# A change to a kernel

A Trainium2 kernel in raw Bass. Each change is traced through the code before it is run; then its result is given, and at the end why.

## The inputs

From the reference program:

~~~python
D_MODEL = 1024
BATCH = 1
SEQ = 256
DEPTH = 2
N_HEADS = 16
HEAD_DIM = D_MODEL // N_HEADS
CONV_WIDTH = 31
D_FF = ((8 * D_MODEL // 3) + 127) // 128 * 128
N_EXPERTS = 8
TOP_K = 2
Q_BLOCK = 128
EPS = 1e-6
N_A_LAYERS = (DEPTH + 1) // 2
N_B_LAYERS = DEPTH - N_A_LAYERS
N_DENSE = (DEPTH + 1) // 2
N_MOE = DEPTH // 2
FORGET_BIAS_MEAN = 2.0
DEPTH_2 = 1
HEAD_DIM_2 = 64
MIX_WIDTH = D_MODEL
ATT_HEADS = 8
GDN_HEADS = 8
ATT_WIDTH = ATT_HEADS * HEAD_DIM_2
GDN_WIDTH = GDN_HEADS * HEAD_DIM_2
MOBA_BLOCK = 256
MOBA_TOPK = 3
MOBA_QCHUNK = 32
GDN_CHUNK = 64
CONV_WIDTH_2 = 4
D_FF_2 = 4 * D_MODEL
REL_BUCKETS = 32
REL_MAX_EXACT = 16
REL_MAX_DIST = 128
IN_SIZES = [ATT_WIDTH, ATT_WIDTH, ATT_WIDTH, 3 * GDN_WIDTH, GDN_WIDTH, GDN_HEADS, GDN_HEADS]
IN_COLS = sum(IN_SIZES)
_drawn_inputs = setup_inputs
def setup_inputs(seed=0):
    out = dict(first_inputs(seed))
    for name, value in second_inputs(seed + 1).items():
        if name != "x":
            out[name + "_2"] = value
    return out
def setup_inputs(seed=0):
    import zlib
    import numpy as np
    out = dict(_drawn_inputs(seed))
    spreads = {}
    factors = {}
    for name, (base, spread) in spreads.items():
        noise = np.random.default_rng([zlib.crc32(name.encode()), seed]).standard_normal(out[name].shape)
        drawn = base * np.exp(spread * noise) if base else spread * noise
        out[name] = __import__('jax').numpy.asarray(drawn.astype(out[name].dtype))
    for name, factor in factors.items():
        out[name] = (out[name] * factor).astype(out[name].dtype)
    return out
~~~

## The kernel

This version passes the check below. Parts that the changes do not touch are left out, as marked.

~~~python
from contextlib import ExitStack
import numpy as np
import concourse.bass as bass
from concourse import mybir
F32 = mybir.dt.float32
I32 = mybir.dt.int32
F32R = mybir.dt.float32r
ALU = mybir.AluOpType
ACT = mybir.ActivationFunctionType
AX = mybir.AxisListType.X
P = 128
D = 1024
SEQ = 256
TT = SEQ // P
DC = D // P
EPS = 1e-6
NEG = -1e30
HEADS = 16
DH = 64
TAPS = 31
FF = 2816
FT = FF // P
EXPERTS = 8
ATT2 = 512
GH = 8
CHUNK = 64
# ... lines 27 to 29 left out
BUCKETS = 32
LEVELS = 6
# ... lines 32 to 34 left out
SLOTS = 6
UNIT = 4096
N_WIN, N_WOUT, N_FFN, N_Q, N_KV, N_O = 4, 2, 17, 2, 4, 2
NATIVE = N_WIN + N_WOUT
# ... lines 39 to 42 left out
HALF = UNIT // 2
HALVES = 33
PAIRED = 30
# ... lines 46 to 49 left out
CONST_NAMES = ["ident", "anti", "causal", "blockdecay", "before", "ones", "iota", "tri64", "all64"]
CONST = {n: i * P for i, n in enumerate(CONST_NAMES)}
LEVEL0 = len(CONST_NAMES) * P
IOTA8 = LEVEL0 + LEVELS * P
EPSCOL = IOTA8 + EXPERTS
HK = 384
N_CONST = EPSCOL + 1
VEC = {}
# ... lines 58 to 65 left out
R_RB, R_ALOG, R_DT, R_NORM = 0, 8, 16, 24
N_ROW = 24 + DH
# ... lines 68 to 84 left out
    for lv in range(LEVELS):
# ... lines 86 to 95 left out
    bias = np.zeros((BUCKETS, 2 * HK), np.float32)
# ... lines 97 to 102 left out
        self.full, self.free, self.uses, self.at, self.next = full, free, [0] * 8, {}, 0
    def add(self, name):
        b = self.next
        self.at[name] = (b, self.uses[b])
        self.uses[b] += 1
        self.next = (b + 1) % 8
    def add_at(self, name, b):
        self.at[name] = (b, self.uses[b])
# ... lines 111 to 118 left out
def build(nc, dr, out, dbg=None):
    with ExitStack() as ctx:
        def sb(name, cols, dt=F32):
            return ctx.enter_context(nc.sbuf_tensor(name, [P, cols], dt))
        sems = {}
        def S(name):
            if name not in sems:
                sems[name] = ctx.enter_context(nc.semaphore(name))
            return sems[name]
# ... lines 128 to 131 left out
        with nc.sbuf_tensor("ring", [P, SLOTS * UNIT], F32) as ring:
# ... lines 133 to 137 left out
        h_t, h_r = sb2("h_t", TT * D)
        ht_t, ht_r = sb2("ht_t", DC * SEQ)
        big, big_r = sb2("big", 8192)
        f1, f1_r = sb2("f1", 2048)
        f2, f2_r = sb2("f2", 2048)
        f3, f3_r = sb2("f3", 2048)
        g1 = sb("g1", 2048)
        gb = sb("gb", 2 * D)
        cst = sb("cst", N_CONST)
        vec = sb("vec", N_VEC)
        nar = sb("nar", N_NARROW)
        row = sb("row", N_ROW)
        ss = sb("ss", 16)
        mid, mid_r = sb2("mid", 512)
        nl = sb("nl", DC * (HEADS + 2 * GH), F32R)
        rt = sb("rt", 512)
        nit = sb("nit", 8, I32)
        ps = [ctx.enter_context(nc.psum_tensor(f"ps{b}", [P, 512], F32)) for b in range(8)]
        X = x_t[:, :].rearrange("p (t d) -> p t d", t=TT)
# ... lines 157 to 159 left out
        def C(name, n=P):
            return cst[:, CONST[name]:CONST[name] + n]
# ... lines 162 to 166 left out
        post = Banks(pre.full, pre.free)
# ... lines 168 to 194 left out
        for tt in range(TT):
# ... lines 196 to 209 left out
        post.uses = list(pre.uses)
# ... lines 211 to 214 left out
        for tt in range(TT):
# ... lines 216 to 223 left out
        for tt in range(TT):
            for j in range(3):
                post.add(("tm", tt, j))
        for tt in range(TT):
            post.add(("v2", tt))
        plan_attention(post, 1, GH)
        for tt in range(TT):
            for q in range(2):
# ... lines 232 to 251 stand in the diff
                post.add(("UW", tt, q))
        for c in range(3):
            post.add(("B", c))
            if c:
                post.add(("T", c))
# ... lines 257 to 266 stand in the diff
        plan_norm(post, 7)
        for i in range(FT2 // 2):
            post.add_at(("up", i), i % 4)
        for tt in range(TT):
            for c in range(2):
                post.add_at(("mlp", tt, c), 4 + 2 * tt + c)
        def opened(pe, B, name):
            b, k = B.at[name]
            if k:
                pe.wait_ge(B.free[b], k)
            return ps[b]
        def closed(B, name, ins):
            ins.then_inc(B.full[B.at[name][0]], 1)
        def filled(eng, B, name):
            b, k = B.at[name]
            eng.wait_ge(B.full[b], k + 1)
            return ps[b]
        def let_go(B, name, ins):
            b, k = B.at[name]
            ins.then_inc(B.free[b], 1)
            return B.free[b], k + 1
# ... lines 288 to 311 left out
        U = big[:, 0:DC * UPAD].rearrange("p (c s) -> p c s", c=DC)
# ... lines 313 to 327 left out
        KT = f1[:, :].rearrange("p (c s) -> p c s", s=SEQ)
# ... lines 329 to 342 left out
        GS = big[:, 6912:6913]
        CP = big[:, 6920:6924]
        POSI = rt[:, 0:24].rearrange("p (t i) -> p t i", t=TT)
        GATI = rt[:, 24:48].rearrange("p (t i) -> p t i", t=TT)
        UP2 = SEQ + TAPS2 - 1
        GU_ = big[:, 0:12 * UP2].rearrange("p (c s) -> p c s", c=12)
# ... lines 349 to 355 left out
        ZS = f2[:, 1024:2048].rearrange("p (t n) -> p t n", t=TT)
        QDT = f1[0:DH, :].rearrange("p (h s) -> p h s", s=SEQ)
        ATG = g1[:, :].rearrange("p (t h s) -> p t h s", t=TT, h=GH)
        SPARE = ring[:, 4 * UNIT:SLOTS * UNIT]
# ... lines 360 to 368 stand in the diff
        KN = [TM[:, tt, 1, :] for tt in range(TT)]
        UW = h_t[:, :].rearrange("p (t h n) -> p t h n", t=TT, n=2 * DH)
        def states(a):
            return a.rearrange("p (h v) -> p h v", v=DH)
        GI = [None] + [states(big[0:DH, 3072 + 512 * k:3584 + 512 * k]) for k in range(2)]
        TR = [None] + [states(big[0:DH, 512 * k:512 * (k + 1)]) for k in range(2)]
        ST = [None] + [states(big[0:DH, 1024 + 512 * k:1536 + 512 * k]) for k in range(3)]
        BU = [None, states(big[0:DH, 2560:3072]), states(big[0:DH, 6144:6656])]
        OG = big[:, 4096:5120].rearrange("p (t n) -> p t n", t=TT)
        OSQ = big[:, 5120:6144].rearrange("p (t n) -> p t n", t=TT)
        M2 = h_t[:, :].rearrange("p (t d) -> p t d", t=TT)
        BETA = mid[:, 0:16].rearrange("p (t h) -> p t h", t=TT)
        GLOG = mid[:, 16:32].rearrange("p (t h) -> p t h", t=TT)
        GC = mid[:, 32:48].rearrange("p (t h) -> p t h", t=TT)
        NGC = mid[:, 48:64].rearrange("p (t h) -> p t h", t=TT)
        EG = mid[:, 64:80].rearrange("p (t h) -> p t h", t=TT)
        EGL = mid[:, 80:96].rearrange("p (t h) -> p t h", t=TT)
# ... lines 386 to 392 stand in the diff
        def pre_unit(h):
            if h < FFN_HALVES:
                return NATIVE + h // 2, h % 2
            return NATIVE + N_FFN + (h - FFN_HALVES) // 2, (h - FFN_HALVES) % 2
        todo = {"high_pre": 0, "low_pre": 0, "half_pre": 0, "high_post": 2, "low_post": 2, "half_post": 0}
# ... lines 398 to 402 left out
        def _(sp):
            sp.dma_start(X, dr["x"].rearrange("(t p) d -> p t d", p=P)).then_inc(S("ld_x"), 16)
            sp.dma_start(cst[:, :], dr["const"]).then_inc(S("ld_const"), 16)
            sp.dma_start(vec[:, :], dr["vec"]).then_inc(S("ld_vec"), 16)
            sp.dma_start(nar[:, :], dr["narrow"]).then_inc(S("ld_narrow"), 16)
            sp.dma_start(row[:, :], dr["rows"].partition_broadcast(P)).then_inc(S("ld_row"), 16)
            sp.dma_start(gb[:, 0:D], dr["gains"][0, :].partition_broadcast(P)).then_inc(S("ld_gb0"), 16)
            sp.dma_start(gb[:, D:2 * D], dr["gains"][1, :].partition_broadcast(P)).then_inc(S("ld_gb1"), 16)
            sp.dma_start(g1[0:BUCKETS, 0:2 * HK], dr["bias"]).then_inc(S("ld_bias"), 16)
            ws = dr["ws"]
            for n in range(N_PRE):
# ... lines 414 to 421 left out
                cols = HALF if n == NATIVE + N_FFN - 1 else UNIT
                dst = slot(k) if n < NATIVE else raw[:, k * UNIT:(k + 1) * UNIT]
                sp.dma_start(dst[:, 0:cols], ws[n, :, 0:cols]).then_inc(S(f"ld_w{k}"), 16)
            def expert_units(i, e):
                for j in range(LOADS):
# ... lines 427 to 430 left out
                    at, cols = h % 2 * HALF, UNIT if h < PAIRED else HALF
# ... lines 432 to 460 left out
        def _(pool):
            nc.gpsimd.memset(U[:, :, 0:TAPS - 1], 0.0).then_inc(S("pad"), 1)
# ... lines 463 to 467 left out
            nc.gpsimd.memset(big[:, 0:HEADS * SEQ], 0.0).then_inc(S("pad"), 1)
            pool.wait_ge(S("att_done"), 1)
            nc.gpsimd.memset(PTX.bitcast(F32), 0.0).then_inc(S("pad"), 1)
            nc.gpsimd.memset(GS, 0.0).then_inc(S("pad"), 1)
            pool.wait_ge(S("experts_done"), 2)
            nc.gpsimd.memset(GU_[:, :, 0:TAPS2 - 1], 0.0).then_inc(S("pad"), 1)
            pool.wait_ge(S("hk_ready"), 1)
            nc.gpsimd.memset(g1[:, :], 0.0).then_inc(S("pad"), 1)
            pool.dma_start(dr["scratch"], f1[0:GH, 0:HK]).then_inc(S("hk_out"), 16)
            pool.wait_ge(S("hk_out"), 16)
# ... lines 478 to 483 stand in the diff
                nc.scalar.activation(H[:, tt, :], X[:, tt, :], ACT.Square, scale=D ** -0.5,
                                     accum_out=ss[:, tt:tt + 1]).then_inc(S("sumsq"), 1)
                act.wait_ge(S("sumsq"), 2 * order + tt + 1)
                if u == 0 and tt == 0:
                    act.wait_ge(S("ld_const"), 16)
                nc.scalar.activation(ss[:, 4 + tt:5 + tt], ss[:, tt:tt + 1], ACT.Sqrt,
                                     bias=cst[:, EPSCOL:EPSCOL + 1]).then_inc(S("root"), 1)
            if u in split_base:
                for j in range(4):
                    bank = filled(act, B, ("T", u, j))
                    for gname, pair in gains:
                        for c in range(2 * j, 2 * j + 2):
                            src = bank[:, (c % 2) * SEQ:(c % 2 + 1) * SEQ].rearrange("p (t s) -> p t s", t=TT)
                            nc.scalar.activation(pair.hi[:, c], src, ACT.Copy, scale=V(gname, c)).then_inc(S("ht_hi"), 1)
            elif gains:
                transposed(act, B, u, gains, 0)
        def transposed(eng, B, u, gains, half):
            for j in range(half, 4, 2):
                bank = filled(eng, B, ("T", u, j))
                for gname, dst in gains:
                    for c in range(2 * j, 2 * j + 2):
                        src = bank[:, (c % 2) * SEQ:(c % 2 + 1) * SEQ]
# ... lines 506 to 511 left out
                        ins.then_inc(S("ht_act" if half == 0 else "ht_dve"), 1)
                eng.wait_ge(S("ht_act" if half == 0 else "ht_dve"), ht_count[u] * 4 + (j // 2 + 1) * 2)
                eng.sem_inc(B.free[B.at[("T", u, j)][0]], 1)
        ht_count = {0: 0, 3: 1}
        split_base = {1: 0, 2: DC, 5: 3 * DC, 7: 4 * DC}
        def lows_dve(dve, B, u, gains):
            n = split_base[u]
            for j in range(4):
# ... lines 520 to 522 left out
                for gname, pair in gains:
                    for c in range(2 * j, 2 * j + 2):
                        src = bank[:, (c % 2) * SEQ:(c % 2 + 1) * SEQ].rearrange("p (t s) -> p t s", t=TT)
                        nc.vector.scalar_tensor_tensor(pair.lo[:, c], src, V(gname, c), pair.hi[:, c].bitcast(F32),
                                                       ALU.mult, ALU.subtract).then_inc(S("ht_lo"), 1)
            dve.wait_ge(S("ht_lo"), n)
            for j in range(4):
                dve.sem_inc(B.free[B.at[("T", u, j)][0]], 1)
# ... lines 531 to 559 left out
                        ins = nc.tensor.transpose(bank[:, o:o + P], H[:, tt, c * P:(c + 1) * P], C("ident"))
# ... lines 561 to 576 left out
        def queries_act(act, B, name, n):
            QZ = QZS[0 if B is pre else 1]
            bank = filled(act, B, (name, n))
            for i in range(2):
                src, head = bank[:, i * SEQ:(i + 1) * SEQ], 4 * n + 2 * i
# ... lines 582 to 600 left out
        def high_post(act):
            h = count("high_post")
            n, part = h // 2, h % 2
            act.wait_ge(S(f"ld_b{n % RAW}"), 16 * (n // RAW + (n % RAW > 0)))
            if h >= SPLIT:
                act.wait_ge(S("b_used"), h - SPLIT + 1)
            else:
                act.wait_ge(S("last_full"), 1)
            nc.scalar.activation(half_of(wh, h % SPLIT), half_of(raw, 2 * (n % RAW) + part), ACT.Copy).then_inc(S("b_high"), 1)
        def low_post(dve):
            h = count("low_post")
            n, part = h // 2, h % 2
            dve.wait_ge(S("b_high"), h + 1)
            nc.vector.tensor_tensor(half_of(wl, h % SPLIT), half_of(raw, 2 * (n % RAW) + part),
                                    half_of(wh, h % SPLIT).bitcast(F32), ALU.subtract).then_inc(S("b_split"), 1)
# ... lines 616 to 706 left out
        def item_output(act, i):
            act.wait_ge(S("e_used"), i * HALVES + SPLIT)
            act.wait_ge(S("e_miscfree"), i * 7 + 2)
            for c in range(2):
                nc.scalar.activation(YSH[:, c * 512:(c + 1) * 512], ps[4 + c][:, :], ACT.Copy,
                                     scale=GS).then_inc(S("e_ysh"), 1)
        def output_low(dve, i):
            for c in range(2):
                dve.wait_ge(S("e_ysh"), i * 2 + (c + 1))
                cols = slice(c * 512, (c + 1) * 512)
                nc.vector.scalar_tensor_tensor(YSL[:, cols], ps[4 + c][:, :], GS, YSH[:, cols].bitcast(F32),
                                               ALU.mult, ALU.subtract).then_inc(S("e_ys"), 1)
        def gathered(t, half):
            return t[:, 4 * half:4 * half + 4, :].rearrange("p c s -> p (c s)")
        def gather_act(act, misc, half, bank=ps[7]):
            act.wait_ge(S("e_misc"), misc)
            nc.scalar.activation(gathered(HTGH, half), bank[:, :], ACT.Copy).then_inc(S("e_hh"), 1)
        def gather_low(dve, n, half, bank=ps[7]):
            dve.wait_ge(S("e_hh"), n)
            nc.vector.tensor_tensor(gathered(HTGL, half), bank[:, :], gathered(HTGH, half).bitcast(F32),
                                    ALU.subtract).then_inc(S("e_miscfree"), 1)
        def mix_act(act, name):
            for tt in range(TT):
# ... lines 730 to 735 left out
                nc.scalar.activation(ss[:, 12:13], ss[:, 8 + 2 * tt:9 + 2 * tt], ACT.Identity,
                                     bias=ss[:, 9 + 2 * tt:10 + 2 * tt]).then_inc(S(name + "_sq"), 1)
                act.wait_ge(S(name + "_sq"), 3 * tt + 3)
                nc.scalar.activation(ss[:, 4 + tt:5 + tt], ss[:, 12:13], ACT.Sqrt,
                                     bias=cst[:, EPSCOL:EPSCOL + 1]).then_inc(S(name + "_root"), 1)
        def delta_act(act, ch):
            act.wait_ge(S("pad"), 5)
# ... lines 743 to 760 left out
            act.wait_ge(S("pad"), 6)
            for n in range(2):
                queries_act(act, post, "q2", n)
                high_post(act)
            act.wait_ge(S("ab_ready"), 1)
            ch(nc.scalar.activation(BETA, TMP[1], ACT.Exp, scale=-1.0))
            ch(nc.scalar.activation(TMP[2], TMP[0], ACT.Abs))
# ... lines 768 to 773 stand in the diff
            nc.scalar.activation(EGL, TMP[4], ACT.Exp).then_inc(S("eg"), 1)
            nc.scalar.activation(GLAST, GLAST, ACT.Exp).then_inc(S("eg"), 1)
            act.wait_ge(S("l2_ready"), 1)
            nc.scalar.activation(SC2, SC2, ACT.Sqrt).then_inc(S("l2_root"), 1)
        def scan_act(act, ch):
# ... lines 779 to 784 left out
            for tt in range(TT):
                for q in range(2):
# ... lines 787 to 792 left out
                    let_go(post, ("DT", tt, q), ins)
            for lv in range(1, LEVELS):
                for tt in range(TT):
                    for q in range(2):
# ... lines 797 to 802 stand in the diff
                let_go(post, ("UW", tt, 0), ins)
            for c, dst in ((0, ST[1]), (1, BU[1]), (2, BU[2])):
                bank = filled(act, post, ("B", c))
                ins = nc.scalar.activation(dst, states(bank[0:DH, :]), ACT.Copy)
                let_go(post, ("B", c), ins)
# ... lines 808 to 822 stand in the diff
                nc.scalar.activation(MG.hi[:, :, tt], bank[:, :].rearrange("p (c s) -> p c s", s=P), ACT.Copy).then_inc(S("mg_high"), 1)
            high_post(act)
            high_post(act)
        @block.scalar
        def _(act):
# ... lines 828 to 832 left out
            for i in range(DC):
# ... lines 834 to 840 left out
                for n in range(i * per, min((i + 1) * per, len(DIAG))):
                    w = VEC["w_dw"] + TAP_OF[n][1] * DC + TAP_OF[n][0]
                    nc.scalar.activation(DIAG[n], C("ident"), ACT.Copy, scale=vec[:, w:w + 1]).then_inc(S("diag"), 1)
            for i in CONV_PE:
# ... lines 845 to 848 left out
                act.sem_inc(S("conv_pe"), 1)
            for i in range(DC):
                act.wait_ge(S("centred"), i + 1)
                nc.scalar.activation(SQ[:, i, :], CV[:, i, :], ACT.Square).then_inc(S("squares"), 1)
            bank = filled(act, pre, ("var",))
            nc.scalar.activation(MUV, bank[:, 0:SEQ], ACT.Sqrt, scale=1.0 / D, bias=cst[:, EPSCOL:EPSCOL + 1]).then_inc(S("ln_root"), 1)
            act.wait_ge(S("ln_root"), 1)
            act.sem_inc(pre.free[pre.at[("var",)][0]], 1)
            for i in range(DC):
                act.wait_ge(S("ln_y"), i + 1)
                nc.scalar.activation(HT[:, i, :], CV[:, i, :], ACT.Silu, scale=V("ln_g", i),
                                     bias=V("ln_b", i)).then_inc(S("silu_y"), 1)
            act.wait_ge(S("ld_narrow"), 16)
            nc.scalar.activation(NH, nar[:, 0:WR], ACT.Copy).then_inc(S("nar_high"), 1)
# ... lines 863 to 868 left out
            act.wait_ge(S("pad"), 2)
# ... lines 870 to 876 left out
            ins = nc.scalar.activation(FA[0:HEADS, 0, :], bank[0:HEADS, 0:SEQ], ACT.Identity,
                                       bias=V("b_f", 0)[0:HEADS, :])
# ... lines 879 to 961 left out
        def attention_dve(dve, ch, B, a, heads, base, beside=None):
# ... lines 963 to 1064 left out
        def select(dve, dst, i, ahead, done, gate_of):
            if gate_of is None:
                cols = POSI[:, :, 0]
            else:
# ... lines 1069 to 1071 left out
                if ahead == 0:
                    nc.vector.tensor_copy(rt[:, 400:402].unsqueeze(2), GATI[:, :, bass.ds(at, 1)]).then_inc(S("e_cp"), 1)
                dve.wait_ge(S("e_cp"), i * 3 + (1 if ahead else 3))
                cols = CP[:, base:base + 2]
# ... lines 1076 to 1078 left out
        def mix_dve(dve, ch, name, gbn, done):
            dve.wait_ge(S(f"ld_gb{gbn}"), 48 - 16 * gbn)
            for tt in range(TT):
# ... lines 1082 to 1088 left out
                for c in range(2):
                    b, k = post.at[(name, tt, c)]
                    dve.wait_ge(post.free[b], k + 1)
                    dst = X[:, tt, c * 512:(c + 1) * 512]
                    ch(nc.vector.tensor_tensor(dst, dst, M2[:, tt, c * 512:(c + 1) * 512], ALU.add))
                dve.sem_inc(S(done), 1)
        def heads(a):
            return a.rearrange("p t (h d) -> p t h d", d=DH)
        def per_head(a, tt=None):
            if tt is None:
                return a.unsqueeze(3).to_broadcast([P, TT, GH, DH])
            return a[:, tt, :].unsqueeze(2).to_broadcast([P, GH, DH])
        def delta_dve(dve, ch):
            for n in range(12):
                b, k = post.at[("g", n // 2)]
                dve.wait_ge(post.free[b], k + 1)
                if n % 2 == 0:
                    low_post(dve)
                for t in range(TAPS2):
                    w = vec[:, VEC["conv2"] + t * 12 + n:VEC["conv2"] + t * 12 + n + 1]
                    src = GU_[:, n, t:t + SEQ]
# ... lines 1110 to 1124 left out
            dve.sem_inc(S("ab_ready"), 1)
            low_post(dve)
            low_post(dve)
            dve.wait_ge(S("ab_exp"), 1)
            ch(nc.vector.tensor_scalar(BETA, BETA, 1.0, None, ALU.add))
            ch(nc.vector.reciprocal(BETA, BETA))
            ch(nc.vector.scalar_tensor_tensor(TMP[2], TMP[0], 0.0, TMP[2], ALU.max, ALU.add))
# ... lines 1132 to 1137 stand in the diff
                if n == 0:
                    low_post(dve)
            bank = filled(dve, post, ("gcum",))
            v = bank[:, 0:32].rearrange("p (j t n) -> p j t n", j=2, t=TT)
            ch(nc.vector.tensor_copy(GC, v[:, 0]))
            dve.sem_inc(S("gcum_ready"), 1)
# ... lines 1144 to 1149 stand in the diff
            dve.wait_ge(s, k)
            dve.sem_inc(post.free[post.at[("gcum",)][0]], 1)
            dve.sem_inc(S("gc_ready"), 1)
            for tt in range(TT):
# ... lines 1154 to 1162 left out
            dve.sem_inc(S("l2_ready"), 1)
# ... lines 1164 to 1171 left out
        def by_dim(a):
            return a.rearrange("p (h d) -> p h d", d=DH)
        def scaled(dve, ch, h):
# ... lines 1175 to 1186 left out
            else:
                ch.go(mul(VR[:, tt, :, DH:2 * DH], kb, EG))
                ch(mul(VR[:, tt, :, 0:DH], by_dim(TM[:, tt, 2, :]), BETA))
                dve.sem_inc(S("tm_ready"), 1)
        def scan_dve(dve, ch):
# ... lines 1192 to 1195 left out
            for tt in range(TT):
                for q in range(2):
                    for n in ("KBT", "QDT"):
                        bank = filled(dve, post, (n, tt, q))
                        src = bank[0:DH, :].rearrange("p (h s) -> p h s", s=P)
# ... lines 1201 to 1224 stand in the diff
            def masked(tt, lv):
# ... lines 1226 to 1235 stand in the diff
                    s, k = let_go(post, ("C0", tt, q), ins)
                    dve.wait_ge(s, k)
# ... lines 1238 to 1243 stand in the diff
                        b, k = post.at[("Z", tt, lv, 1)]
                        dve.wait_ge(post.full[b], k + 1)
                        masked(tt, lv + 1)
# ... lines 1247 to 1252 stand in the diff
                                dve.wait_ge(post.full[b], k + 1)
                            d = dst[:, q * 512:(q + 1) * 512]
                            ins = nc.vector.tensor_tensor(d, d, bank[:, :], ALU.subtract)
                            s, k = let_go(post, (n, tt, lv, q), ins)
                            dve.wait_ge(s, k)
                        dve.sem_inc(S(f"level{tt}"), 1)
# ... lines 1259 to 1262 left out
            dve.wait_ge(S("gi_ready"), 2)
# ... lines 1264 to 1267 left out
            for tt in range(TT):
                for q in range(2):
                    bank = filled(dve, post, ("QA", tt, q))
                    d = QDT[:, 4 * q:4 * q + 4, tt * P:(tt + 1) * P]
                    ins = nc.vector.tensor_tensor(d, d, bank[0:DH, :].rearrange("p (h s) -> p h s", s=P), ALU.subtract)
                    let_go(post, ("QA", tt, q), ins)
            for c in (1, 2):
                bank = filled(dve, post, ("ST", c))
                b, k = post.at[("B", c)]
# ... lines 1277 to 1302 stand in the diff
                dve.wait_ge(S("mg_high"), tt + 1)
                ins = nc.vector.tensor_tensor(MG.lo[:, :, tt], bank[:, :].rearrange("p (c s) -> p c s", s=P), MG.hi[:, :, tt].bitcast(F32),
                                              ALU.subtract)
                let_go(post, ("og", tt), ins)
            low_post(dve)
            low_post(dve)
        @block.vector
        def _(dve):
# ... lines 1311 to 1315 left out
            dve.wait_ge(S("pad"), 1)
            def glu(i):
                bank = filled(dve, pre, ("a", i))
                b, k = pre.at[("gate", i)]
                dve.wait_ge(pre.free[b], k + 1)
# ... lines 1321 to 1324 left out
                dve.sem_inc(S("glu"), 1)
            def taps(i, n=TAPS):
                for t in range(n):
                    acc = (CV, CVB)[t % 2][:, i, :]
                    src, w = U[:, i, t:t + SEQ], vec[:, VEC["w_dw"] + t * DC + i:VEC["w_dw"] + t * DC + i + 1]
# ... lines 1330 to 1339 left out
                if n < TAPS:
# ... lines 1341 to 1345 left out
                    dve.sem_inc(S("conv"), 1)
# ... lines 1347 to 1516 left out
        def _(pe):
# ... lines 1518 to 1733 left out
            nc.tensor.matmul(bank[:, 0:e8], C("before"), RT[:, 0, :], start=True, stop=True)
            nc.tensor.matmul(bank[:, e8:2 * e8], C("ones"), RT[:, 0, :], start=True, stop=False)
            nc.tensor.matmul(bank[:, e8:2 * e8], C("before"), RT[:, 1, :], start=False, stop=True)
# ... lines 1737 to 1761 left out
            with pe.Fori(0, n_items) as i:
# ... lines 1763 to 1802 left out
                def down_step(s, between=None):
                    n = 4 if s < 5 else 2
                    pe.wait_ge(S("e_at"), i * 6 + (s + 1))
                    for part in range(n // 2):
# ... lines 1807 to 1809 left out
                        for f in range(2):
                            t = 2 * part + f
                            for c in range(2):
                                cols = slice(c * 512, (c + 1) * 512)
# ... lines 1814 to 1901 left out
            for name in (("q2", 0), ("q2", 1), ("k2", 1)):
                b, k = post.at[name]
                pe.wait_ge(post.free[b], k + 1)
# ... lines 1905 to 1910 left out
            for tt in range(TT):
                for q in range(2):
                    for n, src in (("KT", KN[tt]), ("KBT", KB[:, tt, :]), ("QT", QN[tt]), ("QDT", QD[:, tt, :])):
                        bank = opened(pe, post, (n, tt, q))
# ... lines 1915 to 1945 stand in the diff
                    for q in range(2):
                        pe.wait_ge(S(f"level{tt}"), 2 * (lv - 1) + q + 1)
                        bank = opened(pe, post, ("Z", tt, lv, q))
                        for h in range(4 * q, 4 * q + 4):
                            ins = nc.tensor.matmul(bank[:, (h % 4) * P:(h % 4 + 1) * P], CI[tt][:, h * P:(h + 1) * P],
                                                   XI[tt][:, h * P:(h + 1) * P], start=True, stop=True)
                        closed(post, ("Z", tt, lv, q), ins)
                for tt in range(TT):
# ... lines 1954 to 1960 stand in the diff
                                lhs, rhs = (WI[tt], ZI[tt]) if n == "XZ" else (ZI[tt], WI[tt])
                                ins = nc.tensor.matmul(bank[:, (h % 4) * P:(h % 4 + 1) * P], lhs[:, sl], rhs[:, sl], start=True, stop=True)
                            closed(post, (n, tt, lv, q), ins)
            for tt in range(TT):
                for q in range(2):
                    pe.wait_ge(S(f"level{tt}"), 2 * (LEVELS - 1) + q + 1)
# ... lines 1967 to 1971 left out
            def evacuated(name):
                b, k = post.at[name]
                pe.wait_ge(post.free[b], k + 1)
            for c in range(3):
                tt, sl = c // 2, slice((c % 2) * CHUNK, (c % 2 + 1) * CHUNK)
# ... lines 1977 to 1990 left out
            for tt in range(TT):
                for q in range(2):
# ... lines 1993 to 1996 left out
                    closed(post, ("QA", tt, q), ins)
            def next_state(c):
                evacuated(("T", c))
                evacuated(("B", 0) if c == 1 else ("ST", c - 1))
                bank = opened(pe, post, ("ST", c))
# ... lines 2002 to 2025 stand in the diff
            for tt in range(TT):
                pe.wait_ge(S("og_ready"), tt + 1)
                bank = opened(pe, post, ("og", tt))
                for c in range(4):
                    ins = nc.tensor.transpose(bank[:, c * P:(c + 1) * P], OG[:, tt, c * P:(c + 1) * P], ident)
# ... lines 2031 to 2033 left out
            for tt in range(TT):
                b, k = post.at[("og", tt)]
                pe.wait_ge(post.free[b], k + 1)
# ... lines 2037 to 2048 left out
def lay_out(inp):
# ... lines 2050 to 2053 left out
        at = 0
# ... lines 2055 to 2091 left out
    for e in range(EXPERTS):
        g, u, d = (ktile(inp[k][0, e]) for k in ("moe_w_gate", "moe_w_up", "moe_w_down"))
        for s in range(6):
            sl = slice(512 * s, min(512 * (s + 1), FF))
# ... lines 2096 to 2115 left out
    def cols(name, a):
# ... lines 2117 to 2128 left out
    const, bias = shape_constants()
# ... lines 2130 to 2152 left out
~~~

## The check

Each version is built for the chip and then run in the instruction-level simulator with its race detector on. The run must end, and the outputs must be finite and agree with the reference within bounds. A version can fail by a data race, a semaphore race, a deadlock, NaN or inf, wrong values, a read of memory that it has not written, or a refusal by the build. The simulator fills memory that was never written with NaN and refuses most reads of bytes that still belong to an earlier tile.

## Change 1, to the kernel above

~~~diff
--- before.py
+++ after.py
@@ -232,20 +232,20 @@
                 for n in ("KT", "KBT", "QT", "QDT"):
                     post.add((n, tt, q))
         for tt in range(TT):
+            for n in ("DT", "KK"):
+                for q in range(2):
+                    post.add((n, tt, q))
+        for n, tt in (("C0", 0), ("QK", 0), ("QK", 1), ("C0", 1)):
             for q in range(2):
-                post.add(("DT", tt, q))
-                post.add(("KK", tt, q))
-                post.add(("QK", tt, q))
-        for tt in range(TT):
-            for q in range(2):
-                post.add(("C0", tt, q))
+                post.add((n, tt, q))
         for lv in range(1, LEVELS):
             for tt in range(TT):
                 for q in range(2):
                     post.add(("Z", tt, lv, q))
             for tt in range(TT):
                 for q in range(2):
-                    post.add(("XZ", tt, lv, q))
+                    if lv < LEVELS - 1:
+                        post.add(("XZ", tt, lv, q))
                     post.add(("ZW", tt, lv, q))
         for tt in range(TT):
             for q in range(2):
@@ -257,10 +257,10 @@
         for tt in range(TT):
             for q in range(2):
                 post.add(("QA", tt, q))
+        post.add(("o", 0))
         post.add(("ST", 1))
-        post.add(("o", 0))
+        post.add(("o", 1))
         post.add(("ST", 2))
-        post.add(("o", 1))
         plan_four(post, "mix")
         for tt in range(TT):
             post.add(("og", tt))
@@ -360,9 +360,9 @@
         MT = [big[:, 0:1024], SPARE[:, 0:1024]]
         XI = [big[:, 1024:2048], SPARE[:, 1024:2048]]
         WI = [big[:, 2048:3072], SPARE[:, 2048:3072]]
-        ZI = [big[:, 6144:7168], SPARE[:, 3072:4096]]
+        DTs = [big[:, 6144:7168], SPARE[:, 3072:4096]]
+        ZI = [h_t[:, 0:1024], h_t[:, 1024:2048]]
         CI = [big[:, 7168:8192], SPARE[:, 4096:5120]]
-        DTs = ZI
         KTt, KBTt, QTt = ([t[0:DH, at + k * 1024:at + (k + 1) * 1024].rearrange("p (h s) -> p h s", s=P)
                            for t, at in ((big, 3072), (SPARE, 5120))] for k in range(3))
         QN = [TM[:, tt, 0, :] for tt in range(TT)]
@@ -386,7 +386,9 @@
         SC2 = mid[:, 96:128].rearrange("p (j t h) -> p j t h", j=2, t=TT)
         GLAST = mid[:, 128:160].rearrange("p (c h) -> p c h", c=4)
         TMP = [mid[:, 160 + 16 * i:176 + 16 * i].rearrange("p (t h) -> p t h", t=TT) for i in range(5)]
+        GTP = mid[:, 240:240 + SEQ]
         GTR = mid[0:GH, 240:240 + SEQ]
+        IDR, BDR = nl[:, 0:P], nl[:, P:2 * P]
         def pre_last_half(n):
             u = n - NATIVE
             return min(2 * u + 1, FFN_HALVES - 1) if u < N_FFN else FFN_HALVES + 2 * (u - N_FFN) + 1
@@ -478,6 +480,8 @@
             for h in range(GH):
                 src = bass.AP(dr["scratch"].tensor, h * HK, [[1, P], [1, SEQ]])
                 pool.dma_start(HKBS[h // 4][:, h % 4, :], src).then_inc(S("hk_in"), 16)
+            filled(pool, post, ("ab",))
+            nc.gpsimd.memset(GTP, 0.0).then_inc(S("pad"), 1)
         def norm_act(act, B, u, ready, order, gains):
             for tt in range(TT):
                 act.wait_ge(S(ready), 16 if u == 0 else tt + 1)
@@ -768,6 +772,8 @@
             ch(nc.scalar.activation(TMP[2], TMP[2], ACT.Exp, scale=-1.0))
             ch(nc.scalar.activation(TMP[2], TMP[2], ACT.Ln, bias=1.0))
             nc.scalar.activation(TMP[3][:, 0, :], row[:, R_ALOG:R_ALOG + GH], ACT.Exp).then_inc(S("ab_exp"), 1)
+            nc.scalar.activation(IDR, C("ident"), ACT.Copy).then_inc(S("nar_high"), 1)
+            nc.scalar.activation(BDR, C("blockdecay"), ACT.Copy).then_inc(S("nar_high"), 1)
             high_post(act)
             act.wait_ge(S("gc_ready"), 1)
             nc.scalar.activation(EG, GC, ACT.Exp).then_inc(S("eg"), 1)
@@ -797,6 +803,8 @@
                         bank = filled(act, post, ("Z", tt, lv, q))
                         ins = nc.scalar.activation(ZI[tt][:, q * 512:(q + 1) * 512], bank[:, :], ACT.Copy)
                         let_go(post, ("Z", tt, lv, q), ins)
+            high_post(act)
+            high_post(act)
             for tt in range(TT):
                 bank = filled(act, post, ("UW", tt, 0))
                 ins = nc.scalar.activation(UW[:, tt, 0:4, :], bank[:, :].rearrange("p (h n) -> p h n", n=2 * DH), ACT.Copy)
@@ -808,15 +816,14 @@
             b, k = post.at[("UW", 1, 1)]
             act.wait_ge(post.full[b], k + 1)
             nc.scalar.activation(ht_r[:, 0:1024], f3[:, 0:1024], ACT.Copy).then_inc(S("ma_high"), 1)
-            high_post(act)
-            high_post(act)
             for tt in range(TT):
                 bank = filled(act, post, ("o", tt))
-                ins = nc.scalar.activation(OG[:, tt, :], bank[:, :], ACT.Copy)
-                let_go(post, ("o", tt), ins)
-            act.wait_ge(S("o_ms"), 1)
-            nc.scalar.activation(TMP[1], TMP[0], ACT.Sqrt).then_inc(S("o_root"), 1)
-            high_post(act)
+                nc.scalar.activation(OSQ[:, tt, :], bank[:, :], ACT.Square).then_inc(S("o_sq"), 1)
+                if tt == 0:
+                    high_post(act)
+                act.wait_ge(S("o_ms"), tt + 1)
+                nc.scalar.activation(TMP[1][:, tt, :], TMP[0][:, tt, :], ACT.Sqrt, scale=1.0 / DH,
+                                     bias=cst[:, EPSCOL:EPSCOL + 1]).then_inc(S("o_root"), 1)
             high_post(act)
             for tt in range(TT):
                 bank = filled(act, post, ("og", tt))
@@ -1132,6 +1139,11 @@
             ch(nc.vector.scalar_tensor_tensor(GLOG, TMP[2], -1.0, TMP[3][:, 0, :].unsqueeze(1).to_broadcast([P, TT, GH]),
                                               ALU.mult, ALU.mult))
             dve.sem_inc(S("glog"), 1)
+            for tt in range(TT):
+                b, k = post.at[("z", tt)]
+                dve.wait_ge(post.free[b], k + 1)
+            ch(nc.vector.tensor_tensor(heads(ZS), heads(ZS), row[:, R_NORM:R_NORM + DH].unsqueeze(1).unsqueeze(1).to_broadcast([P, TT, GH, DH]),
+                                       ALU.mult))
             dve.wait_ge(S("hk_out"), 16)
             for n in range(2):
                 keys_dve(dve, post, "k2", n)
@@ -1144,6 +1156,7 @@
             ch(nc.vector.tensor_scalar(NGC, GC, -1.0, None, ALU.mult))
             ch(nc.vector.tensor_tensor(TMP[4], v[:, 1], GC, ALU.subtract))
             bank2 = filled(dve, post, ("gT",))
+            dve.wait_ge(S("pad"), 7)
             ch(nc.vector.tensor_copy(GTR, bank2[0:GH, 0:SEQ]))
             ins = nc.vector.tensor_copy(GLAST, bank2[:, SEQ:SEQ + 32].rearrange("p (c h) -> p c h", c=4))
             s, k = let_go(post, ("gT",), ins)
@@ -1201,24 +1214,19 @@
                         d = KBTt[tt][:, 4 * q:4 * q + 4, :] if n == "KBT" else QDT[:, 4 * q:4 * q + 4, tt * P:(tt + 1) * P]
                         ins = nc.vector.tensor_copy(d, src)
                         let_go(post, (n, tt, q), ins)
-            for tt in range(TT):
+            def decayed(n, tt):
                 for q in range(2):
                     b, k = post.at[("DT", tt, q)]
                     dve.wait_ge(post.free[b], k + 1)
-                    bank = filled(dve, post, ("KK", tt, q))
+                    bank = filled(dve, post, (n, tt, q))
                     dt = DTs[tt][:, q * 512:(q + 1) * 512]
-                    ins = nc.vector.tensor_tensor(MT[tt][:, q * 512:(q + 1) * 512], bank[:, :], dt, ALU.mult)
-                    s, k = let_go(post, ("KK", tt, q), ins)
+                    if n == "KK":
+                        ins = nc.vector.tensor_tensor(MT[tt][:, q * 512:(q + 1) * 512], bank[:, :], dt, ALU.mult)
+                    else:
+                        ins = nc.vector.tensor_tensor(ATG[:, tt, 4 * q:4 * q + 4, :], bank[:, :].rearrange("p (h s) -> p h s", s=P),
+                                                      dt.rearrange("p (h s) -> p h s", s=P), ALU.mult)
+                    s, k = let_go(post, (n, tt, q), ins)
                     dve.wait_ge(s, k)
-                    bank = filled(dve, post, ("QK", tt, q))
-                    ins = nc.vector.tensor_tensor(ATG[:, tt, 4 * q:4 * q + 4, :], bank[:, :].rearrange("p (h s) -> p h s", s=P),
-                                                  dt.rearrange("p (h s) -> p h s", s=P), ALU.mult)
-                    s, k = let_go(post, ("QK", tt, q), ins)
-                    dve.wait_ge(s, k)
-            for c in (1, 2):
-                gl = GLAST[0:DH, c, :].unsqueeze(2).to_broadcast([DH, GH, DH])
-                unit = cst[0:DH, CONST["ident"]:CONST["ident"] + DH].unsqueeze(1).to_broadcast([DH, GH, DH])
-                nc.vector.tensor_tensor(GI[c], unit, gl, ALU.mult).then_inc(S("gi_ready"), 1)
             idb = C("ident").unsqueeze(1).to_broadcast([P, GH, P])
             def by_head(a):
                 return a.rearrange("p (h s) -> p h s", s=P)
@@ -1226,10 +1234,10 @@
                 m = cst[:, LEVEL0 + lv * P:LEVEL0 + (lv + 1) * P].unsqueeze(1).to_broadcast([P, GH, P])
                 ch(nc.vector.tensor_tensor(by_head(CI[tt]), by_head(MT[tt]), m, ALU.mult))
                 dve.sem_inc(S(f"ci_ready{tt}"), 1)
-            for tt in range(TT):
+            def begin(tt):
                 masked(tt, 0)
                 nc.vector.tensor_tensor(by_head(WI[tt]), idb, by_head(CI[tt]), ALU.subtract).then_inc(S(f"wi_first{tt}"), 1)
-            for tt in range(TT):
+            def inverse_of_pairs(tt):
                 for q in range(2):
                     bank = filled(dve, post, ("C0", tt, q))
                     ins = nc.vector.tensor_tensor(by_head(XI[tt])[:, 4 * q:4 * q + 4, :], idb[:, 0:4, :], by_head(bank[:, :]), ALU.subtract)
@@ -1238,6 +1246,18 @@
                 dve.wait_ge(S(f"wi_first{tt}"), 1)
                 dve.sem_inc(S(f"level{tt}"), 2)
                 masked(tt, 1)
+            decayed("KK", 0)
+            begin(0)
+            decayed("KK", 1)
+            inverse_of_pairs(0)
+            begin(1)
+            decayed("QK", 0)
+            inverse_of_pairs(1)
+            decayed("QK", 1)
+            for c in (1, 2):
+                gl = GLAST[0:DH, c, :].unsqueeze(2).to_broadcast([DH, GH, DH])
+                unit = cst[0:DH, CONST["ident"]:CONST["ident"] + DH].unsqueeze(1).to_broadcast([DH, GH, DH])
+                nc.vector.tensor_tensor(GI[c], unit, gl, ALU.mult).then_inc(S("gi_ready"), 1)
             for lv in range(1, LEVELS):
                 if lv < LEVELS - 1:
                     for tt in range(TT):
@@ -1247,6 +1267,8 @@
                 for tt in range(TT):
                     for q in range(2):
                         for n, dst in (("XZ", XI[tt]), ("ZW", WI[tt])):
+                            if n == "XZ" and lv == LEVELS - 1:
+                                continue
                             bank = filled(dve, post, (n, tt, lv, q))
                             if n == "XZ":
                                 b, k = post.at[("ZW", tt, lv, q)]
@@ -1277,26 +1299,24 @@
                 dve.wait_ge(post.free[b], k + 1)
                 ins = nc.vector.tensor_tensor(ST[c + 1], BU[c], states(bank[0:DH, :]), ALU.add)
                 let_go(post, ("ST", c), ins)
-            dve.wait_ge(S("ma_high"), 1)
-            nc.vector.tensor_tensor(ht_r[:, 1024:2048], f3[:, 0:1024], ht_r[:, 0:1024].bitcast(F32), ALU.subtract).then_inc(S("ma_low"), 1)
+                if c == 1:
+                    dve.wait_ge(S("ma_high"), 1)
+                    nc.vector.tensor_tensor(ht_r[:, 1024:2048], f3[:, 0:1024], ht_r[:, 0:1024].bitcast(F32),
+                                            ALU.subtract).then_inc(S("ma_low"), 1)
             low_post(dve)
             for tt in range(TT):
-                b, k = post.at[("o", tt)]
-                dve.wait_ge(post.free[b], k + 1)
-            ch(nc.vector.tensor_tensor(OSQ, OG, OG, ALU.mult))
-            ch(nc.vector.tensor_reduce(TMP[0], heads(OSQ), AX, ALU.add))
-            ch(nc.vector.tensor_scalar(TMP[0], TMP[0], 1.0 / DH, EPS, ALU.mult, ALU.add))
-            dve.sem_inc(S("o_ms"), 1)
-            low_post(dve)
-            dve.wait_ge(S("o_root"), 1)
-            ch(nc.vector.reciprocal(TMP[2], TMP[1]))
-            for tt in range(TT):
-                o3 = OG[:, tt, :].rearrange("p (h d) -> p h d", d=DH)
-                ch(nc.vector.tensor_tensor(o3, o3, per_head(TMP[2], tt), ALU.mult))
-                ch(nc.vector.tensor_tensor(o3, o3, row[:, R_NORM:R_NORM + DH].unsqueeze(1).to_broadcast([P, GH, DH]), ALU.mult))
+                dve.wait_ge(S("o_sq"), tt + 1)
+                ch(nc.vector.tensor_reduce(TMP[0][:, tt, :], by_dim(OSQ[:, tt, :]), AX, ALU.add))
+                dve.sem_inc(S("o_ms"), 1)
+                dve.wait_ge(S("o_root"), tt + 1)
+                ch(nc.vector.reciprocal(TMP[2][:, tt, :], TMP[1][:, tt, :]))
+                bank = ps[post.at[("o", tt)][0]]
+                ins = nc.vector.tensor_tensor(by_dim(OG[:, tt, :]), by_dim(bank[:, :]), per_head(TMP[2], tt), ALU.mult)
+                s, k = let_go(post, ("o", tt), ins)
+                dve.wait_ge(s, k)
                 ch(nc.vector.tensor_tensor(OG[:, tt, :], OG[:, tt, :], ZS[:, tt, :], ALU.mult))
                 dve.sem_inc(S("og_ready"), 1)
-            low_post(dve)
+                low_post(dve)
             low_post(dve)
             for tt in range(TT):
                 bank = filled(dve, post, ("og", tt))
@@ -1915,31 +1935,43 @@
                         for h in range(4):
                             ins = nc.tensor.transpose(bank[0:DH, h * P:(h + 1) * P], src[:, (4 * q + h) * DH:(4 * q + h + 1) * DH], ident)
                         closed(post, (n, tt, q), ins)
-            for tt in range(TT):
-                for n in ("KT", "KBT", "QT", "QDT"):
+            def transposed_out(tt, names):
+                for n in names:
                     b, k = post.at[(n, tt, 1)]
                     pe.wait_ge(post.free[b], k + 1)
+            def decays(tt):
                 for q in range(2):
                     bank = opened(pe, post, ("DT", tt, q))
+                    nc.tensor.matmul(bank[:, :].rearrange("p (h s) -> p h s", s=P), IDR, BDR.unsqueeze(1).to_broadcast([P, 4, P]),
+                                     start=True, stop=False)
                     for h in range(4):
-                        o = bank[:, h * P:(h + 1) * P]
-                        nc.tensor.matmul(o, ident[0:GH, 4 * q + h:4 * q + h + 1].to_broadcast([GH, P]), GTR[:, tt * P:(tt + 1) * P],
-                                         start=True, stop=False)
-                        ins = nc.tensor.matmul(o, ident, C("blockdecay"), start=False, stop=True)
+                        ins = nc.tensor.matmul(bank[:, h * P:(h + 1) * P], ident[:, 4 * q + h:4 * q + h + 1].to_broadcast([P, P]),
+                                               GTP[:, tt * P:(tt + 1) * P], start=False, stop=h == 3)
                     closed(post, ("DT", tt, q), ins)
-                    for n, src in (("KK", KBTt[tt]), ("QK", QTt[tt])):
-                        bank = opened(pe, post, (n, tt, q))
-                        for h in range(4):
-                            ins = nc.tensor.matmul(bank[:, h * P:(h + 1) * P], KTt[tt][:, 4 * q + h, :], src[:, 4 * q + h, :],
-                                                   start=True, stop=True)
-                        closed(post, (n, tt, q), ins)
-            for tt in range(TT):
+            def within(n, tt, src):
+                for q in range(2):
+                    bank = opened(pe, post, (n, tt, q))
+                    for h in range(4):
+                        ins = nc.tensor.matmul(bank[:, h * P:(h + 1) * P], KTt[tt][:, 4 * q + h, :], src[:, 4 * q + h, :],
+                                               start=True, stop=True)
+                    closed(post, (n, tt, q), ins)
+            def first_level(tt):
                 pe.wait_ge(S(f"ci_ready{tt}"), 1)
                 for q in range(2):
                     bank = opened(pe, post, ("C0", tt, q))
                     for h in range(4 * q, 4 * q + 4):
                         ins = nc.tensor.transpose(bank[:, (h % 4) * P:(h % 4 + 1) * P], CI[tt][:, h * P:(h + 1) * P], ident)
                     closed(post, ("C0", tt, q), ins)
+            pe.wait_ge(S("nar_high"), 3)
+            for tt in range(TT):
+                decays(tt)
+                transposed_out(tt, ("KT", "KBT"))
+                within("KK", tt, KBTt[tt])
+            first_level(0)
+            for tt in range(TT):
+                transposed_out(tt, ("QT", "QDT"))
+                within("QK", tt, QTt[tt])
+            first_level(1)
             for lv in range(1, LEVELS):
                 for tt in range(TT):
                     pe.wait_ge(S(f"ci_ready{tt}"), lv + 1)
@@ -1954,7 +1986,7 @@
                     for q in range(2):
                         b, k = post.at[("Z", tt, lv, q)]
                         pe.wait_ge(post.free[b], k + 1)
-                        for n in ("XZ", "ZW"):
+                        for n in ("XZ", "ZW") if lv < LEVELS - 1 else ("ZW",):
                             bank = opened(pe, post, (n, tt, lv, q))
                             for h in range(4 * q, 4 * q + 4):
                                 sl = slice(h * P, (h + 1) * P)
@@ -2002,24 +2034,27 @@
                 for h in range(GH):
                     ins = nc.tensor.matmul(bank[0:DH, h * DH:(h + 1) * DH], TR[c][:, h, :], ST[c][:, h, :], start=True, stop=True)
                 closed(post, ("ST", c), ins)
-            def outputs(tt):
+            def inside(tt):
+                bank = opened(pe, post, ("o", tt))
+                for h in range(GH):
+                    nc.tensor.matmul(bank[:, h * DH:(h + 1) * DH], ATG[:, tt, h, :], UW[:, tt, h, 0:DH], start=h == 0, stop=h == GH - 1)
+            def from_states(tt):
                 evacuated(("QA", tt, 0))
                 evacuated(("QA", tt, 1))
-                bank = opened(pe, post, ("o", tt))
-                for h in range(GH):
-                    cols = slice(h * DH, (h + 1) * DH)
-                    for half in range(2):
-                        c, sl = 2 * tt + half, slice(half * CHUNK, (half + 1) * CHUNK)
-                        ins = nc.tensor.matmul(bank[sl, cols], ATG[:, tt, h, sl], UW[:, tt, h, 0:DH], start=True, stop=c == 0)
-                        if c:
-                            ins = nc.tensor.matmul(bank[sl, cols], QDT[:, h, c * CHUNK:(c + 1) * CHUNK], ST[c][:, h, :],
-                                                   start=False, stop=True)
+                bank = ps[post.at[("o", tt)][0]]
+                for half in range(1 - tt, 2):
+                    c, sl = 2 * tt + half, slice(half * CHUNK, (half + 1) * CHUNK)
+                    for h in range(GH):
+                        ins = nc.tensor.matmul(bank[sl, h * DH:(h + 1) * DH], QDT[:, h, c * CHUNK:(c + 1) * CHUNK], ST[c][:, h, :],
+                                               start=False, stop=True, skip_group_check=True)
                 closed(post, ("o", tt), ins)
+            inside(0)
             next_state(1)
-            outputs(0)
+            inside(1)
             next_state(2)
+            from_states(0)
             evacuated(("ST", 2))
-            outputs(1)
+            from_states(1)
             pe.wait_ge(S("ma_low"), 1)
             for c in range(2):
                 tokens(post, [("mix", tt, c) for tt in range(TT)], MA, 0, True, False)
~~~

### Trace

1. Hunks in order.
- Plan: banks now DT, KK per tile, then C0(0), QK(0), QK(1), C0(1); no XZ at level 5; tail order o0, ST1, o1, ST2.
- Buffers: `DTs` keeps the old ZI bytes; `ZI` moves to `h_t`, shared with `UW`; new `GTP` [128,256] over `GTR`; `IDR`, `BDR` are `nl[:, 0:128]` and `nl[:, 128:256]`, float32r.
- Pool: waits on bank ("ab",), zeroes `GTP`, `pad` +1.
- ACT: writes `IDR`, `BDR` (`nar_high` +2); two `high_post` move before the UW copies; o banks are squared into `OSQ`, with a Sqrt per tile.
- DVE: `ZS` times the norm row; `pad` ≥ 7 before the `GTR` copy; decayed, begin and inverse_of_pairs reordered; `ma_low` moves; OG is made from the bank.
- PE: DT group opened by IDR×BDR; the o group is split into `inside` and `from_states`.

2. Width of `nl`: DC × (HEADS + 2·GH) = 8 × 32 = 256 columns, so both slices fit. `GTP` ends at column 496 of the 512 in `mid`. `nl` is sized for the narrow weights, 16 heads plus 16 a/b columns per chunk. Do the ACT writes overwrite bytes that PE still reads? They follow `act.wait_ge(S("ab_ready"), 1)`, which DVE raises after the a/b results; the PE lines that read `nl` are left out. `nar_high` gets one printed increment at the `NH` copy plus two new ones, making 3, equal to `pe.wait_ge(S("nar_high"), 3)`. An earlier wait for 1 comes before the a/b products, and so before the new increments.

3. `pad`. Printed increments: U 1, big 2, PTX 3, GS 4, GU_ 5, g1 6, GTP 7. Can `act.wait_ge(S("pad"), 6)` be met by the new one instead of g1's? Pool waits on `hk_out` between them but not on `pad`. If ("ab",) can only fill after ACT has passed its wait for 6, the order holds; that PE stretch is left out. The GPSIMD page of the Trainium skill warns that consecutive Pool instructions are no barrier between cores, but each core takes its instructions in order, so memset 7 cannot finish before memset 6. DVE's wait for 7 needs all seven and orders the zeroing before the `GTR` copy. PE reads `GTP` in `decays` after the KBT and QDT transposes of `KB` and `QD`, which DVE writes after that `ch` copy. Rows 8 to 127 are zeros, not NaN.

4. DT values. The first matmul has `start=True` and writes all 512 columns with identity × blockdecay, four times over. The four `start=False` matmuls add on set bits. lhsT[k,m] = ident[k,4q+h] selects row 4q+h of `GTP`, the same sum as before. Float32r narrows blockdecay, a mask constant whose values are left out. Both operands are float32r, written by ACT under the name `nl`, with 4 × 128 = 512 moving columns, which is one bank. The Trainium skill does not say whether a step-0 middle dimension on a float32r moving operand, or float32r and fp32 matmuls in one group, is refused. This stays open.

5. Banks of the scan start, numbered from DT(0,0) = 0. DT0 takes 0,1; KK0 2,3; DT1 4,5; KK1 6,7; C0(0) 0,1; QK0 2,3; QK1 4,5; C0(1) 6,7; Z level 1 takes 0 to 3. PE order: DT0, KK0, DT1, KK1, C0(0), QK0, QK1, C0(1).
- C0(0) needs `ci_ready0` from `begin(0)`, after KK0, and DT0 freed by ACT.
- QK0 needs KK0 freed, QK1 needs DT1 freed, C0(1) needs KK1 freed and `begin(1)`.
- DVE runs `decayed("QK", 0)`, `inverse_of_pairs(1)`, `decayed("QK", 1)`. PE's QK1 waits on nothing from DVE, so C0(1) arrives.
- Z(1,1,q) on banks 2,3 needs QK0 freed, done early. XZ on banks 4 to 7 needs QK1 and C0(1) freed, both before the DVE level loop.
No cycle forms.

6. `ZI` in `h_t`. ACT now writes Z apart from `DTs`, so `decayed("QK", 1)` reading `DTs[1]` late is safe. Does `h_t` still hold data that is read? `TM`, `KB`, `QD`, `VR` are defined in lines left out; `VR` is read by the UW matmuls after all levels, and if it lay in `h_t` the old UW copies would already overlap it. Overlap with `UW`: `UW[:, tt]` is columns tt·1024 onward, exactly `ZI[tt]`. The UW matmul waits for `level{tt}` ≥ 2·5+q+1 = 11 or 12.
- UW(0,0) covers columns 0 to 511 and needs level0 ≥ 11, raised after ZW(0,5,0) was filled and consumed; that group is the last reader of those columns.
- ZW(0,5,1) reads columns 512 to 1023, covered by q=1 at 12.
The halves match.

7. Level counts: 2 from `inverse_of_pairs`, plus 2 per level × 5, gives 12. At level 5 the `continue` skips only XZ; `sem_inc(level)` sits outside the inner loop. XI's last update at level 4 feeds Z at level 5.

8. Weight split counts. ACT: two calls moved up, then one at tt 0, one after the loop, two at the end; four became four. DVE in the tail, without the last two: before 1+1+2 = 4, now 1+2+1 = 4. The moved `high_post` pair waits on `b_used`, whose PE increments are left out. Earlier halves belong to projections before the scan, and the pair moved only past the UW and B copies.

9. The o group. `inside(tt)` has `start=h == 0`, which clears the bits of its bank on all quadrants; heads 1 to 7 overwrite on clear bits and set them. `next_state` uses other banks (o0, ST1, o1, ST2 are four consecutive ones), so the bits survive. `from_states(0)` runs half 1, c=1; `from_states(1)` runs c=2,3; both accumulate. lhsT `ATG[:, tt, h, :]` over 128 columns equals the two old halves. Is `ATG` written in time? UW fills follow DVE's `level` increments to 11 and 12, which follow `decayed("QK", 1)` with its self-wait. Are the `UW` copies complete before `inside(0)`? The B, T and QA stages before it read `UW` in lines left out and carry those waits. The removed `evacuated(QA)` moved to `from_states`, where `QDT` is read. `opened(o0)` and `opened(o1)` reuse banks eight names back, freed before the ST stage.

10. Readers of o. ACT squares after `filled`; DVE waits `o_sq`, then reads the bank, so the two engines do not overlap on it. ACT's tt 1 Square is on another bank. Sqrt(x/64 + eps) matches the removed lines. `TMP[0]` and `TMP[1]` slices are ordered by `o_ms` and `o_root`. ACT's `high_post` at tt 0 comes before `o_ms`; DVE's first `low_post` needs only a half split already made by the moved pair. `OG` and `OSQ` (big 4096 to 6144) overlay KBT and QT of tile 0, long consumed; `GI` ends at 4096. The norm gain is folded into `ZS` after the ("z", tt) frees, once.

11. Weighing. No printed line gives a certain fault; counts of `pad`, `nar_high`, levels and splits agree. The riskiest new access is ACT and DVE writing `UW` over `ZI` in `h_t`, closed by `pe.wait_ge(S(f"level{tt}"), 2 * (LEVELS - 1) + q + 1)`. Open risks are a build refusal of the float32r broadcast matmul and an unseen tenant of `h_t` or `nl`. The forecast is a pass.

Verdict before the run: it passes the check (chance of passing: 62 in 100).

### Result

The version passed the check. It also gave the right result on a Trainium2 chip.

## Why change 1 passed

A near version failed with a data race:

~~~text
RaceCondition: Single-core race (core 0)
WRITE(big) without proper synchronization with prior op READ(big) which is DVE instruction #1188, but this WRITE is only synchronized with DVE instructions through #1186.
Prior Instruction I-3927 : DVE TensorTensor wait:S[full2]>=28 out=[dt.float32@g1_set:[[2048, 128], [1, 512]]] in=[dt.float32@ps2_set:[[512, 128], [1, 512]], dt.float32@big_set+6144:[[8192, 128], [1, 512]]] op=AluOpType.mult  update:S[free2]++1
Current Instruction I-1753 : ACT Activation wait:S[full0]>=30 out=[dt.float32@big_set+6144:[[8192, 128], [1, 512]]] in=[dt.float32@ps0_set:[[512, 128], [1, 512]], 0, 1, 0] func=ActivationFunctionType.Copy  update:S[free0]++1
~~~

From that version to this one:

~~~diff
--- before.py
+++ after.py
@@ -361,7 +361,7 @@
         XI = [big[:, 1024:2048], SPARE[:, 1024:2048]]
         WI = [big[:, 2048:3072], SPARE[:, 2048:3072]]
-        ZI = [big[:, 6144:7168], SPARE[:, 3072:4096]]
+        DTs = [big[:, 6144:7168], SPARE[:, 3072:4096]]
+        ZI = [h_t[:, 0:1024], h_t[:, 1024:2048]]
         CI = [big[:, 7168:8192], SPARE[:, 4096:5120]]
-        DTs = ZI
         KTt, KBTt, QTt = ([t[0:DH, at + k * 1024:at + (k + 1) * 1024].rearrange("p (h s) -> p h s", s=P)
                            for t, at in ((big, 3072), (SPARE, 5120))] for k in range(3))
@@ -2038,5 +2038,5 @@
                 bank = opened(pe, post, ("o", tt))
                 for h in range(GH):
-                    nc.tensor.matmul(bank[:, h * DH:(h + 1) * DH], ATG[:, tt, h, :], UW[:, tt, h, 0:DH], start=h == 0, stop=False)
+                    nc.tensor.matmul(bank[:, h * DH:(h + 1) * DH], ATG[:, tt, h, :], UW[:, tt, h, 0:DH], start=h == 0, stop=h == GH - 1)
             def from_states(tt):
                 evacuated(("QA", tt, 0))
@@ -2047,5 +2047,5 @@
                     for h in range(GH):
                         ins = nc.tensor.matmul(bank[sl, h * DH:(h + 1) * DH], QDT[:, h, c * CHUNK:(c + 1) * CHUNK], ST[c][:, h, :],
-                                               start=False, stop=half == 1 and h == GH - 1)
+                                               start=False, stop=True, skip_group_check=True)
                 closed(post, ("o", tt), ins)
             inside(0)
~~~

The place most at risk was the decay buffer. The change reorders DVE so that `decayed("QK", 0)` runs after `inverse_of_pairs(0)`. That function raises `level0` by 2 and `ci_ready0` to 2, which is what PE waits for before the level 1 Z matmuls of tile 0. ACT then copies Z out behind `filled(act, post, ("Z", tt, lv, q))` alone. Nothing in that chain waits for the QK product to finish reading `DTs[0]`.

The near version still had `DTs = ZI`, so both names meant `big[:, 6144:7168]`. Its message shows that pair: I-3927 on DVE multiplies `ps2` by `big_set+6144` into `g1`, which is `ATG`, and I-1753 on ACT copies `ps0` over `big_set+6144`. The rule comes from the message: a write must be ordered by a semaphore after an earlier read by another engine. The kernel before the change also had `DTs = ZI`, but there all four QK products, each followed by `dve.wait_ge(s, k)`, came before any `level` increment.

The line that keeps this version free of that race is `ZI = [h_t[:, 0:1024], h_t[:, 1024:2048]]`. Its new neighbour `UW` overwrites those columns only after `pe.wait_ge(S(f"level{tt}"), 2 * (LEVELS - 1) + q + 1)`, 11 or 12, which follows the ZW matmuls of level 5, the last readers of each half.

The trace in hindsight. Step 6 decided it: `ZI` apart from `DTs`, and `UW` behind level 11 or 12. It named tile 1's late read; the message shows tile 0. Step 5 is right at "Z(1,1,q) on banks 2,3 needs QK0 freed": in the plan's (tt, lv, q) order banks 0,1 hold tile 0, banks 2,3 tile 1, and only the latter wait for QK0, which is why tile 0 raced. Step 5 is wrong at "PE's QK1 waits on nothing from DVE": `transposed_out(tt, ("QT", "QDT"))` waits for the QDT bank that DVE frees, but DVE does so before `decayed("KK", 0)`, so no cycle forms. Banks 4 to 7 of level 1 hold XZ and ZW of tile 0 in turn, not XZ alone. Step 8 lists six `high_post` calls, and its "four became four" holds only without the last two; the moved pair also passed the `ma_high` copy, not only the UW and B copies.

Steps 2, 3, 6, 8 and 9 rested on left-out lines: readers of `nl`, the ("ab",) order, tenants of `h_t`, `b_used`, the `UW` waits. The result settles step 4's doubt: the float32r broadcast matmul builds and was right on the chip. No unseen tenant of `h_t` or `nl` caused a reported race.

To carry over. When a change moves a reader later in an engine's program, past the increments that release the next stage, list every name that aliases the bytes it reads (such as `DTs = ZI`) and check that the next writer still waits for that read or has bytes of its own.
